# A change to a kernel

A Trainium2 kernel in Tile for eight cores. Each change is traced through the code before it is run; then its result is given, and at the end why.

## The inputs

From the reference program:

~~~python
D_MODEL = 2048
BATCH = 1
SEQ = 512
DEPTH = 2
GRID_W = 64
CTX_LEN = 256
EPS = 1e-6
CHUNK = 128
A_WIDTH = D_MODEL // 2
A_GROUPS = 8
A_GROUP_DIM = A_WIDTH // A_GROUPS
B_HEADS = 8
B_QK_DIM = 64
B_V_DIM = 2 * B_QK_DIM
B_QK_WIDTH = B_HEADS * 2 * B_QK_DIM
B_WIDTH = B_HEADS * B_V_DIM
Q_BLOCK = 128
ROPE_BASE = 10000.0
C_WIDTH = D_MODEL
C_CONV_W = 31
C_PAD = (C_CONV_W - 1) // 2
A_U_END = A_WIDTH
A_V_END = A_U_END + A_WIDTH
A_G_END = A_V_END + A_WIDTH
B_Q_END = A_G_END + B_QK_WIDTH
B_K_END = B_Q_END + B_QK_WIDTH
B_V_END = B_K_END + B_WIDTH
EVEN_IN = B_V_END + B_WIDTH
EVEN_MIX = A_WIDTH + B_WIDTH
ODD_IN = 3 * C_WIDTH
N_EVEN = (DEPTH + 1) // 2
N_ODD = DEPTH // 2
kernel_name = "hybrid_gmlp_diffattn_conformer_prefix_dit"
_first_inputs = setup_float32
~~~

The reference program's inputs, by name, type and shape, before any split over the cores:

~~~text
x: bfloat16 [1, 512, 2048]
c: bfloat16 [1, 2048]
ctx: bfloat16 [1, 256, 2048]
c_ctx: bfloat16 [2048]
e_norm_g: bfloat16 [1, 2048]
e_ada_w: bfloat16 [1, 2048, 6144]
e_ada_b: bfloat16 [1, 6144]
e_w_in: bfloat16 [1, 2048, 7168]
e_a_vnorm_g: bfloat16 [1, 1024]
e_a_ws: bfloat16 [1, 8, 128, 128]
e_a_bs: bfloat16 [1, 8, 128]
e_b_qnorm_g: bfloat16 [1, 64]
e_b_knorm_g: bfloat16 [1, 64]
e_b_lambda: bfloat16 [1, 4, 64]
e_b_onorm_g: bfloat16 [1, 128]
e_w_out: bfloat16 [1, 2048, 2048]
o_norm_g: bfloat16 [1, 2048]
o_ada_w: bfloat16 [1, 2048, 6144]
o_ada_b: bfloat16 [1, 6144]
o_w_in: bfloat16 [1, 2048, 6144]
o_dw_w: bfloat16 [1, 31, 2048]
o_dw_b: bfloat16 [1, 2048]
o_ln_g: bfloat16 [1, 2048]
o_ln_b: bfloat16 [1, 2048]
o_w_out: bfloat16 [1, 2048, 2048]
~~~

## The kernel

This version passes the check below. Parts that the changes do not touch are left out, as marked.

~~~python
import numpy as np
from concourse import bass, mybir
from concourse.libnrt import PhysicalAddress
from concourse.replica_groups import get_dma_mask_from_physical, logical_to_physical_core_id
AF = mybir.ActivationFunctionType
OP = mybir.AluOpType
AX = mybir.AxisListType
BF, F32, F16, I32 = mybir.dt.bfloat16, mybir.dt.float32, mybir.dt.float16, mybir.dt.int32
ALL = ("core_a", "core_b", "hbm")
ENG = {mybir.EngineType.PE, mybir.EngineType.Activation, mybir.EngineType.DVE, mybir.EngineType.Pool, mybir.EngineType.SP}
P = 128
EPS = 1e-6
LAMBDA_INIT = 0.2
def input_shard_spec():
    return {
        "e_norm_g": (None, ALL),
        "e_a_vnorm_g": (None, ALL),
        "e_a_ws": (None, ALL, None, None),
        "e_a_bs": (None, ALL, None),
        "e_w_out": (None, None, ALL),
        "o_norm_g": (None, ALL),
        "o_dw_w": (None, None, ALL),
# ... lines 23 to 27 left out
def rope_tables():
    inv = 10000.0 ** (-np.arange(0, 32, 2, dtype=np.float32) / 32)
    pos = np.arange(512)
    ar = (pos // 64).astype(np.float32)[:, None] * inv[None]
    ac = (pos % 64).astype(np.float32)[:, None] * inv[None]
    ang = np.concatenate([ar, ar, ac, ac], axis=-1).astype(np.float32)
    sign = np.repeat(np.array([-1, 1, -1, 1], np.float32), 16)
    t = np.stack([np.cos(ang), np.sin(ang) * sign], axis=1)
    return np.ascontiguousarray(t.reshape(4, 128, 2, 64).transpose(1, 0, 2, 3).reshape(128, 512)).astype(np.float32)
def kernel(tc, ins, outs):
    nc = tc.nc
    out = outs[0]
    V, S, T, G = nc.vector, nc.scalar, nc.tensor, nc.gpsimd
    sync = nc.sync
    with (
        tc.tile_pool(name="cst", bufs=1) as cst,
        tc.tile_pool(name="big", bufs=1) as big,
        tc.tile_pool(name="ex", bufs=1) as ex,
        tc.tile_pool(name="wk", bufs=2) as wk,
        tc.psum_pool(name="ps", bufs=2) as ps,
    ):
        def psB(name):
            return ps.tile([P, 2, 512], F32, name=name, tag="B", bufs=2)
        def psS(name, dt=F32):
            n = 512 if dt == F32 else 1024
            return ps.tile([P, n], dt, name=name, tag="s", bufs=4)
# ... lines 54 to 56 left out
        def row2(a):
            return a[0].rearrange("(j c) -> j c", c=P)
        def ada_b(dst, src, r0):
            for s in range(3):
                sync.dma_start(out=dst[r0 + 2 * s:r0 + 2 + 2 * s, :],
                               in_=src[0, bass.ds(pid * 256 + s * 2048, 256)].rearrange("(j c) -> j c", c=P))
        sa = cst.tile([32, P], BF, name="sa")
        se = cst.tile([32, P], BF, name="se")
        xrt = big.tile([P, 6, 2048], BF, name="xrt", tag="xr")
# ... lines 66 to 68 left out
        ada = big.tile([P, 3, 16, 256], BF, name="ada", tag="ada")
# ... lines 70 to 72 left out
        idf = cst.tile([P, P], F32, name="idf")
        V.memset(se[:], 0.0)
        w0v = ins["e_w_in"][0].rearrange("(t p) (s c) -> t p s c", p=P, s=7)
        w0a = big.tile([P, 16, 512], BF, name="w0a", tag="w0a")
        def w0a_load(t):
            sync.dma_start(out=w0a[:, t].rearrange("p (s c) -> p s c", s=4), in_=w0v[t][:, 3:7, hd])
# ... lines 79 to 88 left out
        rb = cst.tile([P, 640], BF, name="rb")
        nc.gpsimd.memset(rb[:], 0.0)
        w0s = ins["e_w_in"][0].rearrange("(t p) (s c) -> s p t c", p=P, s=7)
        w0b = big.tile([P, 3, 16, P], BF, name="w0b", tag="w0b")
        sb = cst.tile([P, P], BF, name="sb")
        V.memset(sb[:], 0.0)
        rope = cst.tile([P, 4, 2, 64], F32, name="rope")
        wsr = cst.tile([P, P], BF, name="wsr")
# ... lines 97 to 111 left out
        xo = big.tile([P, 4, 256], BF, name="xo")
        wo0 = big.tile([P, 16, 256], BF, name="wo0")
        gt_ = cst.tile([P, 8], F32, name="gt_")
# ... lines 115 to 131 left out
        def after(tile, c):
            sync.dma_start(out=gt_[:, c:c + 1], in_=tile[:, 0:1])
        a0m = ex.tile([P, 8], F32, name="a0m")
        a0g = ex.tile([P, 8, 8], F32, name="a0g")
        st0m = ex.tile([P, 4], F32, name="st0m")
        st0g = ex.tile([P, 8, 4], F32, name="st0g")
        yam = ex.tile([P, 512], BF, name="yam")
        yag = ex.tile([P, 8, 512], BF, name="yag")
        HS = (slice(0, 256), slice(256, 512))
        YS = (slice(0, 256), slice(256, 384), slice(384, 512))
        YQ = ((0, 1), (2,), (3,))
        ybm = [ex.tile([P, q.stop - q.start], BF, name=f"ybm{q.start}") for q in YS]
        ybt = ex.tile([P, 4096], BF, name="ybt")
        ybg = [ybt[:, 8 * q.start:8 * q.stop].rearrange("p (r f) -> p r f", r=8) for q in YS]
        sh1m = ex.tile([P, 2], F32, name="sh1m")
        sh1g = ex.tile([P, 8, 2], F32, name="sh1g")
        st1m = ex.tile([P, 4], F32, name="st1m")
        st1g = ex.tile([P, 8, 4], F32, name="st1g")
        x1m = [[ex.tile([P, h.stop - h.start], BF, name=f"x1m{h.start}{j}") for j in range(2)] for h in HS]
        x1t_ = ex.tile([P, 8192], BF, name="x1t_")
        x1g = [[x1t_[:, 4096 * h + 2048 * j:4096 * h + 2048 * j + 2048].rearrange("p (r f) -> p r f", r=8) for j in range(2)]
               for h in range(2)]
        st2m = ex.tile([P, 8], F32, name="st2m")
        st2g = ex.tile([P, 8, 8], F32, name="st2g")
        y2m_ = ex.tile([P, 1024], BF, name="y2m_")
# ... lines 157 to 163 left out
        with tc.manual_schedule(engines=ENG), tc.collective(replica_groups=[list(range(8))], shared_outs=[d[:] for d in dests], sems=24) as cc:
            free_sems = list(cc.sems)
            def gather(dst, src):
                s = free_sems.pop()
                n = cc.remote_dma_broadcast_einops(dst, src[:], remote_sem=s, repeat="R p f -> S p R f")
                cc.wait_inc(s, n, acquire=[dst])
# ... lines 170 to 183 left out
            def rsqrt(dst, src, shape, E=V):
                k = "v" if E is V else "g"
                h = wk.tile(shape, F32, name="rs_h", tag="rs_h" + k)
                ti = wk.tile(shape, I32, name="rs_i", tag="rs_i" + k)
                t = wk.tile(shape, F32, name="rs_t", tag="rs_t" + k)
# ... lines 189 to 201 left out
            idb = cst.tile([P, P], BF, name="idb")
            idh = cst.tile([P, P], F16, name="idh")
            V.tensor_copy(idb[:], idf[:])
            V.tensor_copy(idh[:], idf[:])
            onesb = cst.tile([P, P], BF, name="onesb")
            onesf = cst.tile([P, P], F32, name="onesf")
            G.memset(onesb[:], 1.0)
            G.memset(onesf[:], 1.0)
            ssx = cst.tile([P, 6, 2], F32, name="ssx")
            rx = cst.tile([P, 6], F32, name="rx")
            xT = big.tile([P, 16, 768], BF, name="xT", tag="hi")
            def x_T(i):
                for h in range(2):
                    pt = psS("pt", BF)
                    for k in range(8):
                        t = 8 * h + k
                        T.transpose(pt[:, k * P:(k + 1) * P], xr[i][:, t * P:(t + 1) * P], idb[:])
                    (S.copy if h == 0 else V.tensor_copy)(xT[:, 8 * h:8 * h + 8, i * P:(i + 1) * P],
                                                          pt[:].rearrange("p (t c) -> p t c", c=P))
            def x_stats(i):
                for h in range(2):
                    j1 = wk.tile([P, 1024], BF, name="junk1", tag="f2k", bufs=4)
                    xs = xr[i][:, h * 1024:(h + 1) * 1024]
                    if h == 0:
                        S.activation(j1[:], xs, AF.Square, accum_out=ssx[:, i, 0:1])
                    else:
                        V.scalar_tensor_tensor(j1[:], xs, 1.0, xs, op0=OP.mult, op1=OP.mult, accum_out=ssx[:, i, 1:2])
            sac = cst.tile([32, P], F32, name="sac")
# ... lines 230 to 232 left out
            ch = cst.tile([P, 16, 4], F16, name="ch")
            pcv = pc[:, 0:32].rearrange("p (c t) -> p t c", c=2)
            V.tensor_copy(ch[:, :, 0:2], pcv)
            V.tensor_tensor(ch[:, :, 2:4], pcv, ch[:, :, 0:2], op=OP.subtract)
            def ada_mv(w, s, dst, first=True):
                for t in range(16):
                    for j in range(2):
                        T.matmul(dst[:, j * 4:j * 4 + 4], lhsT=w[:, s, t, j * P:(j + 1) * P], rhs=ch[:, t, :],
                                 start=(first and t == 0 and j == 0), stop=(t == 15), skip_group_check=True)
# ... lines 242 to 245 left out
            sm = cst.tile([P, P], F32, name="sm")
            V.tensor_copy(sm[:, 0:8], psm[:, 0:8])
            mb = cst.tile([P, 4, 2], F32, name="mb")
            mg = cst.tile([P, 2, 2], F32, name="mg")
# ... lines 250 to 261 left out
            def bcast_rows_d(vec, name):
                d = wk.tile([P, 2, 512], BF, name=name + "_d", tag="f2k", bufs=4)
                vl = wk.tile([P, 4], F32, name=name + "_l", tag="vl")
                vh = wk.tile([P, 4], BF, name=name + "_h", tag="vh")
                V.tensor_copy(vh[:], vec[:, 0:4])
                for i in range(4):
                    V.tensor_scalar(d[:, 0, i * P:(i + 1) * P], idb[:], vec[:, i:i + 1], None, op0=OP.mult)
                V.tensor_tensor(vl[:], vec[:, 0:4], vh[:], op=OP.subtract)
                for i in range(4):
                    V.tensor_scalar(d[:, 1, i * P:(i + 1) * P], idb[:], vl[:, i:i + 1], None, op0=OP.mult)
                return d
            def bcast_rows_pe(d, name):
                p = psS(name)
                for q in range(2):
                    T.matmul(p[:], lhsT=onesb[:], rhs=d[:, q, :], start=(q == 0), stop=(q == 1))
                return p
            def bcast_rows(vec, name):
                return bcast_rows_pe(bcast_rows_d(vec, name), name)
            def bcast_consts():
# ... lines 281 to 298 left out
                lamt = cst.tile([P, 2, 64], F32, name="lamt")
# ... lines 300 to 302 left out
            bc = cst.tile([P, 512], F32, name="bc")
            bsb = cst.tile([P, P], F32, name="bsb")
            cg = cst.tile([P, 4, 2, 64], F32, name="cg")
            sg = cst.tile([P, 4, 2, 64], F32, name="sg")
            nlam = cst.tile([P, 1], F32, name="nlam")
            def lam_consts(lamt):
                lam2 = cst.tile([P, 2], F32, name="lam2")
                V.tensor_reduce(lam2[:], lamt[:], axis=AX.X, op=OP.add)
                S.activation(lam2[:], lam2[:], AF.Exp)
                V.tensor_tensor(nlam[:], lam2[:, 1:2], lam2[:, 0:1], op=OP.subtract)
                V.tensor_scalar(nlam[:], nlam[:], -LAMBDA_INIT, None, op0=OP.add)
# ... lines 314 to 319 left out
            inv = cst.tile([P, 6], F32, name="inv")
            qa = [psB("qa0"), psB("qa1")]
            sh4 = cst.tile([P, 16, 4], F16, name="sh4")
            def acc(i):
                return qa[i // 2][:, i % 2, :]
            def a_of(t, c):
                r, j = t // 2, t % 2
                return a0g[:, r, j * 2 + c:j * 2 + c + 1]
            def wprime(t):
                o = (t % 4) * 768
                wh, wl = wring[:, o:o + 512], wring[:, o + 512:o + 768]
                V.tensor_scalar(wh, w0a[:, t, :], a_of(t, 0), None, op0=OP.mult)
                V.scalar_tensor_tensor(wl, w0a[:, t, 0:256], a_of(t, 0), wh[:, 0:256], op0=OP.mult, op1=OP.subtract)
                return wh, wl
            def wprime_c(t):
                o = (t % 4) * 384
                wh, wl = wcr[:, o:o + 256], wcr[:, o + 256:o + 384]
                S.activation(wh, w0a[:, t, 128:384], AF.Copy, scale=a_of(t, 1))
                V.scalar_tensor_tensor(wl, w0a[:, t, 128:256], a_of(t, 1), wh[:, 0:128], op0=OP.mult, op1=OP.subtract)
                return wh, wl
            def pass_x(t, rows):
                wh, wl = wp[t]
                for i in rows:
                    T.matmul(acc(i), lhsT=xT[:, t, i * P:(i + 1) * P], rhs=wh, start=(t == 0), stop=False)
                for i in rows:
                    T.matmul(acc(i)[:, 0:256], lhsT=xT[:, t, i * P:(i + 1) * P], rhs=wl, start=False, stop=False)
            def pass_c(u):
                wh, wl = wpc[u]
                for i in range(2):
                    xs = xT[:, u, (4 + i) * P:(5 + i) * P]
                    o = cx[:, i * 256:(i + 1) * 256]
                    T.matmul(o, lhsT=xs, rhs=wh, start=(u == 0 and i == 0), stop=False, skip_group_check=True)
                    T.matmul(o[:, 0:128], lhsT=xs, rhs=wl, start=False, stop=False, skip_group_check=True)
            def sh_w(t, secs):
                for q in secs:
                    w = w0a[:, t, q * P:(q + 1) * P] if q < 4 else w0b[:, q - 4, t, :]
                    T.matmul(pw7[:, q * 4:q * 4 + 4], lhsT=w, rhs=sh4[:, t, :], start=(t == 0 and q == 0), stop=(t == 15),
                             skip_group_check=True)
            shc = cst.tile([P, 7, 2], F32, name="shc")
            shl = cst.tile([P, 7, 2], F32, name="shl")
            sh3p = cst.tile([P, 42 + 125], F16, name="sh3p")
            sh3 = sh3p[:, 0:42].rearrange("p (q c x) -> p q c x", c=2, x=3)
            shr = cst.tile([P, 9 * P], F16, name="shr")
            i3p = cst.tile([P, 18 + 125], F16, name="i3p")
            i3 = i3p[:, 0:18].rearrange("p (i x) -> p i x", x=3)
            ir = cst.tile([P, 6 * P], F16, name="ir")
            rwz = [cst.tile([P, 512], BF, name="rwz")]
            for z in (sh3p, shr, i3p, ir, *rwz):
                G.memset(z[:], 0.0)
            def split3(dst, col, pat):
                h, l = pat
                for x in h:
                    V.tensor_copy(dst(x), col)
                V.tensor_tensor(dst(l), col, dst(h[0]), op=OP.subtract)
            def sh_cols(q0, q1):
                pq = pw7[:, q0 * 4:q1 * 4].rearrange("p (s m c) -> p s m c", m=2, c=2)
                V.tensor_copy(shl[:, q0:q1], pq[:, :, 1, :])
                V.tensor_tensor(shc[:, q0:q1], pq[:, :, 0, :], shl[:, q0:q1], op=OP.add)
                split3(lambda x: sh3[:, q0:q1, :, x], shc[:, q0:q1], ((0, 2), 1))
            def sh_rows(secs, c0):
                pr = psS("psr", F16)
                for n, (q, c) in enumerate(secs):
                    T.transpose(pr[:, n * P:(n + 1) * P], sh3p[:, 6 * q + 3 * c:6 * q + 3 * c + P], idh[:])
                S.copy(shr[0:3, c0:c0 + len(secs) * P], pr[0:3, 0:len(secs) * P])
            def x_rstd():
                t = wk.tile([P, 6], F32, name="xs_t", tag="xs_t")
                V.tensor_tensor(t[:], ssx[:, :, 0], ssx[:, :, 1], op=OP.add)
                V.tensor_scalar(t[:], t[:], 1.0 / 2048, EPS, op0=OP.mult, op1=OP.add)
                rsqrt(rx[:], t[:], [P, 6])
                V.tensor_tensor(inv[:], t[:], rx[:], op=OP.mult)
                split3(lambda x: i3[:, :, x], inv[:], ((0, 1), 2))
            def x_rstd_pe():
                pr = psS("pir", F16)
                for i in range(6):
                    T.transpose(pr[:, i * P:(i + 1) * P], i3p[:, 3 * i:3 * i + P], idh[:])
                S.copy(ir[0:3, :], pr[0:3, 0:6 * P])
            def x_rexp():
                for lo, n, g, r0 in ((0, 4, 4, 0), (16, 2, 2, 4)):
                    v = rexp[:, lo:lo + n * g].rearrange("p (i g) -> p i g", g=g)
                    V.tensor_copy(v, rx[:, r0:r0 + n].unsqueeze(2).broadcast_to([P, n, g]))
                V.scalar_tensor_tensor(r2e[:], rexp[:], 1.0 / 64, rexp[:], op0=OP.mult, op1=OP.mult)
            def x_rstd_b():
                prx = bcast_rows_pe(dhr[0], "prx")
                S.copy(rxb[:], prx[:])
            rexp = cst.tile([P, 20], F32, name="rexp")
            r2e = cst.tile([P, 20], F32, name="r2e")
            rxb = wcr[:, 1536:2560].bitcast(F32)
            LAG = 4
# ... lines 408 to 416 left out
            for t in range(16 + LAG):
# ... lines 418 to 446 left out
                if t == 10:
# ... lines 448 to 451 left out
                    wsT = cst.tile([P, P], BF, name="wsT")
# ... lines 453 to 457 left out
                if t == 10:
                    pg = psS("pg")
                    ada_mv(ada, 2, pg[:, 0:8])
                    gt0 = cst.tile([P, 2], F32, name="gt0")
                    pgv = pg[:, 0:8].rearrange("p (j c) -> p j c", c=4)
                    gtl = cst.tile([P, 2], F32, name="gtl")
# ... lines 464 to 483 left out
            v16 = cst.tile([P, 6, P], F16, name="v16")
            gbg = wcr[:, 2560:3584].bitcast(F32).rearrange("p (i c) -> p i c", i=4)
            ssk = cst.tile([P, 20], F32, name="ssk")
            rk = cst.tile([P, 20], F32, name="rk")
            qn = {}
            def src_qk(i):
                if i < 4:
                    return acc(i)[:, 0:256].rearrange("p (g d) -> p g d", d=64), slice(i * 4, i * 4 + 4)
                j = i - 4
                return cx[:, j * 256:j * 256 + 128].rearrange("p (g d) -> p g d", d=64), slice(16 + 2 * j, 18 + 2 * j)
            def ev_sq(i):
                s, sl = src_qk(i)
                n = s.shape[1]
                sq = wk.tile([P, 4, 64], F32, name="sqk", tag="f1k", bufs=7)
                S.activation(sq[:, 0:n], s, AF.Square)
                V.tensor_reduce(ssk[:, sl], sq[:, 0:n], axis=AX.X, op=OP.add)
            def ev_rs(sl):
                V.tensor_tensor(ssk[:, sl], ssk[:, sl], r2e[:, sl], op=OP.mult)
                V.tensor_scalar(ssk[:, sl], ssk[:, sl], EPS, None, op0=OP.add)
                rsqrt(rk[:, sl], ssk[:, sl], [P, sl.stop - sl.start])
                V.tensor_tensor(rk[:, sl], rk[:, sl], rexp[:, sl], op=OP.mult)
            def ev_qn(i):
                s, sl = src_qk(i)
                n = s.shape[1]
                qn[i] = cst.tile([P, n, 64], F32, name=f"qn{i}")
                V.tensor_tensor(qn[i][:, 0:n], s, rk[:, sl].unsqueeze(2).broadcast_to([P, n, 64]), op=OP.mult)
            def ev_v(i):
                if i < 4:
                    S.activation(v16[:, i, :], acc(i)[:, 256:384], AF.Copy, scale=rx[:, i:i + 1])
                    S.activation(gbg[:, i, :], acc(i)[:, 384:512], AF.Silu, scale=rx[:, i:i + 1])
                    G.tensor_tensor(gbg[:, i, :], gbg[:, i, :], bc[:, 384:512], op=OP.mult)
                else:
                    S.activation(v16[:, i, :], cx[:, (i - 4) * 256 + 128:(i - 4) * 256 + 256], AF.Copy, scale=rx[:, i:i + 1])
            tqs = {}
            def rope1(i):
                ev_qn(i)
                R = wk.tile([P, 4, 64], F32, name="R", tag="f1k", bufs=7)
                Bm = None
                if i < 4:
                    Bm = wk.tile([P, 4, 64], F32, name="Bm", tag="f1k", bufs=7)
# ... lines 524 to 535 left out
            def rope2(i):
                R, Bm = tqs[i]
                tq = wk.tile([P, 640], F16, name="tq", tag="tq", bufs=2)
# ... lines 539 to 548 left out
                G.tensor_tensor(tq[:, 0:P].rearrange("p (g d) -> p g d", d=64), R[:, 2:4], tv[:, kb:kb + 2, 0:64], op=OP.subtract)
            def rope_pe(i, copy=S.copy):
                tq = tqs[i]
                pq = psS("pq", F16)
# ... lines 553 to 562 left out
            ado = big.tile([P, 3, 16, 256], BF, name="ado", tag="ada")
            adov = ins["o_ada_w"][0].rearrange("(t p) (s d) -> s p t d", p=P, s=3)
            for s in (1, 0, 2):
                sync.dma_start(out=ado[:, s], in_=adov[s][:, :, own])
            sync.dma_start(out=xo[:], in_=ins["x"][0].rearrange("(i p) d -> p i d", p=P)[:, :, own])
            sync.dma_start(out=wo0[:], in_=ins["e_w_out"][0].rearrange("(t p) d -> p t d", p=P))
            w1 = big.tile([P, 3, 16, 256], BF, name="w1", tag="xr")
            w1v = ins["o_w_in"][0].rearrange("(t p) (s d) -> s p t d", p=P, s=3)
            att = big.tile([P, 7168], F16, name="att", tag="w0a")
            QT = att[:, 0:1024].rearrange("p (m c) -> p m c", m=2)
            prs = [att[:, 4096 + 768 * i:4864 + 768 * i] for i in range(4)]
            KT = att[:, 1024:2560].rearrange("p (m c) -> p m c", m=2)
            KL = att[:, 2560:4096].rearrange("p (m c) -> p m c", m=2)
            G.memset(att[64:P, 2560:4096], 0.0)
            def fill(dst, q, t0, t1):
                for t in range(t0, t1):
                    T.matmul(dst[:], lhsT=w0bh[:, q - 4, t, :], rhs=xT[:, t, 0:512], start=(t == 0), stop=False)
                if t1 == 16:
                    c0 = 768 + (q - 4) * P
                    T.matmul(dst[:], lhsT=shr[:, c0:c0 + P], rhs=ir[:, 0:512], start=False, stop=True)
# ... lines 583 to 599 left out
            gv = cst.tile([P, 4, P], F32, name="gv")
            ugm = wring[:, 3072:4096].bitcast(F32)
            gsq = wk.tile([P, 4, P], F32, name="gsq", tag="f2k", bufs=4)
            smh = cst.tile([P, 1], F32, name="smh")
            G.tensor_scalar(smh[:], sm[:, 22:23], 0.5, None, op0=OP.mult)
            G.tensor_scalar(bsb[:], bsb[:], 0.5, None, op0=OP.mult)
            rope1(0)
            rope1(1)
            rope2(0)
            for i in range(4):
                S.activation(gv[:, i, :], pv[:, i * P:(i + 1) * P], AF.Gelu, scale=rx[:, i:i + 1])
            pu = psS("pu")
            fill(pu, 4, 0, 10)
# ... lines 613 to 631 left out
            um = wk.tile([P, 512], F32, name="um", tag="f2k", bufs=4)
# ... lines 633 to 639 left out
            sgg = wk.tile([P, 512], F32, name="sgg", tag="f2k", bufs=4)
# ... lines 641 to 648 left out
            th = wk.tile([P, 512], F32, name="th", tag="f2k", bufs=4)
            S.activation(th[:], sgg[:], AF.Tanh, scale=0.5)
            S.preload_act_table_set("natural_log_exp_and_others")
            wo1 = big.tile([P, 16, 256], BF, name="wo1", tag="w0b")
            prs += [wo1[:, 3 * i:3 * i + 3, :].rearrange("p a b -> p (a b)").bitcast(F16) for i in range(2)]
            nl2 = cst.tile([P, 2], F32, name="nl2")
            G.memset(nl2[:, 0:1], 1.0)
            G.tensor_copy(nl2[:, 1:2], nlam[:])
            sums = {}
            def scores_pe(qt, m):
                qs = slice(qt * P, (qt + 1) * P)
                sc = psB("sc")
                for k0, k1, o in ((0, 512, sc[:, 0, :]), (512, 768, sc[:, 1, 0:256])):
                    T.matmul(o, lhsT=QT[:, m, qs], rhs=KT[:, m, k0:k1], start=True, stop=False)
                    T.matmul(o, lhsT=QT[:, m, qs], rhs=KL[:, m, k0:k1], start=False, stop=True)
                return sc[:].rearrange("p a b -> p (a b)")[:, 0:768]
            def scores_ev(qt, m, scf):
                nm = wk.tile([P, 1], F32, name="nm", tag="nm", bufs=4)
                V.tensor_reduce(nm[:], scf, axis=AX.X, op=OP.max, negate=True)
                if m == 0:
                    sums[qt] = wk.tile([P, 2], F32, name="sums", tag="sums", bufs=4)
                S.activation(prs[(qt * 2 + m) % 6], scf, AF.Exp, bias=nm[:], accum_out=sums[qt][:, m:m + 1])
            def scores(qt, m):
                scores_ev(qt, m, scores_pe(qt, m))
            def diag_w(qt, E=V):
                dg = wk.tile([P, 2, P], F16, name="dg", tag="dg")
                rc = wk.tile([P, 2], F32, name="rc", tag="rc", bufs=4)
                V.reciprocal(rc[:], sums[qt][:])
                E.tensor_tensor(rc[:], rc[:], nl2[:], op=OP.mult)
                for m in range(2):
                    E.tensor_scalar(dg[:, m, :], idh[:], rc[:, m:m + 1], None, op0=OP.mult)
                dgs[qt] = dg
            dgs, pps, pos = {}, {}, {}
            osb = {}
            sso = cst.tile([P, 4], F32, name="sso")
            rso = cst.tile([P, 4], F32, name="rso")
            eps_t = cst.tile([P, 1], F32, name="eps_t")
            sgd = cst.tile([P, 1], F32, name="sgd")
            G.memset(eps_t[:], EPS)
            PTs = {}
            def mix_pe(qt):
                pps[qt] = []
                for c in range(2):
                    pp = psS("pp")
                    for kt in range(3 * c, 3 * c + 3):
                        for m in range(2):
                            T.matmul(pp[:, (kt - 3 * c) * P:(kt - 3 * c + 1) * P], lhsT=prs[(qt * 2 + m) % 6][:, kt * P:(kt + 1) * P],
                                     rhs=dgs[qt][:, m, :], start=(m == 0), stop=(m == 1))
                    pps[qt].append(pp)
            def mix_ev(qt, E0, E1):
                PTs[qt] = wk.tile([P, 768], F16, name="PT", tag="PT")
                for c, E in enumerate((E0, E1)):
                    E(PTs[qt][:, c * 384:(c + 1) * 384], pps[qt][c][:, 0:384])
            def pv_pe(qt):
                pos[qt] = psS("po")
                for kt in range(6):
                    T.matmul(pos[qt][:, 0:P], lhsT=PTs[qt][:, kt * P:(kt + 1) * P], rhs=v16[:, kt, :], start=(kt == 0), stop=(kt == 5))
            def pv_ev(qt):
                osb[qt] = wk.tile([P, P], F32, name="osb", tag="osb", bufs=4)
                V.tensor_copy(osb[qt][:], pos[qt][:, 0:P])
            def pv_sq(qt):
                oj = wk.tile([P, P], F32, name="oj", tag="oj")
                S.activation(oj[:], pos[qt][:, 0:P], AF.Square, accum_out=sso[:, qt:qt + 1])
            ybs = {}
            def finish_a(h):
                sl = slice(YQ[h][0], YQ[h][-1] + 1)
                S.activation(rso[:, sl], sso[:, sl], AF.Ln, scale=1.0 / 128, bias=eps_t[:])
                S.activation(rso[:, sl], rso[:, sl], AF.Exp, scale=-0.5)
            def finish_y(h):
                for qt in YQ[h]:
                    ybs[qt] = wk.tile([P, P], BF, name="yb", tag="yb", bufs=4)
                    src = osb[qt][:] if qt < 2 else pos[qt][:, 0:P]
                    V.scalar_tensor_tensor(ybs[qt][:], src, rso[:, qt:qt + 1], gbg[:, qt, :], op0=OP.mult, op1=OP.mult)
            def finish_b(h):
                py = psS("py", BF)
                for i, qt in enumerate(YQ[h]):
                    T.transpose(py[:, i * P:(i + 1) * P], ybs[qt][:], idb[:])
                V.tensor_copy(ybm[h][:], py[:, 0:len(YQ[h]) * P])
                gather(ybg[h], ybm[h])
            vn = cst.tile([P, 4, P], F16, name="vn")
            def gmlp_norm():
                rv = cst.tile([P, 4], F32, name="rv")
                sv0 = cst.tile([P, 4], F32, name="sv0")
                V.tensor_reduce(sv0[:], st0g[:].rearrange("p r i -> p i r"), axis=AX.X, op=OP.add)
                V.tensor_scalar(sv0[:], sv0[:], 1.0 / 1024, EPS, op0=OP.mult, op1=OP.add)
                rsqrt(rv[:], sv0[:], [P, 4], E=G)
                G.tensor_tensor(vn[:], gv[:], rv[:].unsqueeze(2).broadcast_to([P, 4, P]), op=OP.mult)
            def gmlp_mix_pe():
                pmx = psS("pmx")
                for n in range(4):
                    T.matmul(pmx[:, n * P:(n + 1) * P], lhsT=vn[:, n, :], rhs=wsT[:], start=True, stop=True)
                return pmx
            def gmlp_mix(pmx):
                m2 = wk.tile([P, 4, P], F32, name="m2", tag="f2k", bufs=4)
                V.scalar_tensor_tensor(m2[:], pmx[:].rearrange("p (n q) -> p n q", n=4), smh[:],
                                       bsb[:].unsqueeze(1).broadcast_to([P, 4, P]), op0=OP.mult, op1=OP.add)
                return m2
            def gmlp_send(m2, th):
                G.tensor_tensor(yam[:], m2[:].rearrange("p n q -> p (n q)"), th[:], op=OP.mult)
                gather(yag[:], yam)
            m1 = cst.tile([P, 6], F32, name="m1")
            a1 = cst.tile([P, 2], F32, name="a1")
            def odd_ada(s):
                ada_mv(ado, s, po_[:, s * 8:s * 8 + 8])
            def odd_fin():
                pov = po_[:, 0:16].rearrange("p (m c) -> p m c", c=4)
                m1l = cst.tile([P, 4], F32, name="m1l")
                V.tensor_tensor(m1l[:], pov[:, :, 2], sm[:, 10:14], op=OP.add)
                V.tensor_tensor(m1[:, 0:4], pov[:, :, 0], m1l[:], op=OP.add)
                V.scalar_tensor_tensor(a1[:], m1[:, 2:4], 1.0, sm[:, 8:10], op0=OP.add, op1=OP.mult)
            def odd_send():
                G.tensor_copy(sh1m[:], m1[:, 0:2])
                gather(sh1g[:], sh1m)
                for j in range(2):
                    G.tensor_scalar(xa[:, j, :], xoT[:, j, :], a1[:, j:j + 1], None, op0=OP.mult)
                G.tensor_tensor(ga[:], a1[:], gt0[:, 0:2], op=OP.mult)
            def odd_fin2():
                m1l = cst.tile([P, 2], F32, name="m1l2")
                pgv = pog[:, 0:8].rearrange("p (m c) -> p m c", c=4)
                V.tensor_tensor(m1l[:], pgv[:, :, 2], sm[:, 14:16], op=OP.add)
                V.tensor_tensor(m1[:, 4:6], pgv[:, :, 0], m1l[:], op=OP.add)
            ga = cst.tile([P, 2], F32, name="ga")
            id64 = cst.tile([P, 64], BF, name="id64")
            smx = cst.tile([P, 62], F32, name="smx")
            ND = (8, 4)
            def taps_init():
                G.tensor_tensor(id64[:], idb[:, 0:64], idb[:, 64:128], op=OP.add)
                for g in range(2):
                    G.tensor_copy(smx[64 * g:64 * g + 64, :], sm[64 - 64 * g:128 - 64 * g, 32:94])
            def taps(j, E, qs=(0, 1)):
                n = 31 - ND[j]
                shape = [P, n, 64]
                for q in qs:
                    w = (sm[:, 32:94], smx[:, 0:62])[q]
                    w = w.rearrange("p (k j) -> p k j", j=2)[:, ND[j]:31, j]
                    E.tensor_tensor(dgw[:, j, ND[j]:31, q * 64:q * 64 + 64], w.unsqueeze(2).broadcast_to(shape),
                                    id64[:].unsqueeze(1).broadcast_to(shape), op=OP.mult)
            dgw = big.tile([P, 2, 31, P], BF, name="dgw", tag="hi")
            xa = dgw[:].rearrange("p j k c -> p (j k c)")[:, 5888:7936].bitcast(F32).rearrange("p (j c) -> p j c", j=2)
            def warm(n):
                w = psS("warm")
                for _ in range(n):
                    T.matmul(w[:], lhsT=idb[:], rhs=wo0[:, 0:2, :], start=True, stop=True)
# ... lines 792 to 794 left out
            G.tensor_tensor(th[:], th[:], ugm[:], op=OP.add)
            s00 = scores_pe(0, 0)
            s01 = scores_pe(0, 1)
            po_ = psS("po_")
            odd_ada(1)
            warm(2)
            scores_ev(0, 0, s00)
            scores_ev(0, 1, s01)
            S.copy(xoT[:].rearrange("p j c -> p (j c)"), pxo[:])
            sc = scores_pe(1, 0)
            scores_ev(1, 0, sc)
            sc = scores_pe(1, 1)
            odd_ada(0)
            pmx = gmlp_mix_pe()
            diag_w(0)
            scores_ev(1, 1, sc)
            odd_fin()
            sc = scores_pe(2, 0)
            mix_pe(0)
            m2 = gmlp_mix(pmx)
            gmlp_send(m2, th)
            odd_send()
            taps_init()
            taps(0, G, (0,))
            scores_ev(2, 0, sc)
            mix_ev(0, V.tensor_copy, S.copy)
            diag_w(1)
            sc = scores_pe(2, 1)
            mix_pe(1)
            pv_pe(0)
            scores_ev(2, 1, sc)
            pv_ev(0)
            pv_sq(0)
            sc = scores_pe(3, 0)
            scores_ev(3, 0, sc)
            mix_ev(1, V.tensor_copy, S.copy)
            diag_w(2)
            sc = scores_pe(3, 1)
            pv_pe(1)
            mix_pe(2)
            pv_ev(1)
            pv_sq(1)
            finish_a(0)
            scores_ev(3, 1, sc)
            mix_ev(2, V.tensor_copy, S.copy)
            finish_y(0)
            px1 = [psB("px1a"), psB("px1b")]
            def w0(j, hs, src, k0, first, r0=0, r1=8):
                for r in range(r0, r1):
                    T.matmul(px1[j][:, 0, hs], lhsT=wo0[:, k0 + r, j * P:(j + 1) * P], rhs=src[:, r, :],
                             start=(first and r == 0), stop=(not first and r == 7), skip_group_check=True)
            def w0a(j, r0, r1):
                w0(j, slice(0, 512), yag, 0, True, r0, r1)
            def w0b(h):
                for j in range(2):
                    w0(j, YS[h], ybg[h], 8, False)
            def odd_gate_d():
                for j in range(2):
                    G.tensor_scalar(dgt[:, j * P:(j + 1) * P], idf[:], m1[:, 4 + j:5 + j], None, op0=OP.mult)
            def odd_gate():
                pgt = psS("pgt")
                T.matmul(pgt[:, 0:256], lhsT=onesf[:], rhs=dgt[:], start=True, stop=True)
                V.tensor_copy(gtb[:], pgt[:, 0:256])
            sh1b = cst.tile([P, 16], BF, name="sh1b")
            V.tensor_copy(sh1b[:], sh1g[:].rearrange("p r j -> p (r j)"))
            pw1, pog = px1[0][:, 1], px1[1][:, 1]
            shifts = [(q, t) for q in range(6) for t in range(16)]
            def w1shift(n):
                for q, t in shifts[:n]:
                    T.matmul(pw1[:, q:q + 1], lhsT=w1[:, q // 2, t, (q % 2) * P:(q % 2 + 1) * P], rhs=sh1b[:, t:t + 1],
                             start=(t == 0), stop=(t == 15), skip_group_check=True)
                del shifts[:n]
            w0a(0, 0, 2)
            diag_w(3)
            w1shift(16)
            finish_b(0)
            pv_pe(2)
            pv_sq(2)
            finish_a(1)
            mix_pe(3)
            mix_ev(3, V.tensor_copy, S.copy)
            w0a(0, 2, 4)
            pv_pe(3)
            finish_y(1)
            pv_sq(3)
            finish_a(2)
            finish_b(1)
            finish_y(2)
            w0a(0, 4, 7)
            finish_b(2)
            w0a(0, 7, 8)
            w0a(1, 0, 8)
            ada_mv(ado, 2, pog[:, 0:8])
            odd_fin2()
            late = big.tile([P, 12288], BF, name="late", tag="ada")
# ... lines 890 to 895 left out
            shw = cst.tile([P, 6], F32, name="shw")
            w0b(0)
            for h, hs in enumerate(HS):
# ... lines 899 to 901 left out
                for j in range(2):
                    V.scalar_tensor_tensor(x1m[h][j][:], px1[j][:, 0, hs], ga[:, j:j + 1], xa[:, j, hs], op0=OP.mult, op1=OP.add)
                    gather(x1g[h][j], x1m[h][j])
            for j in range(2):
                V.scalar_tensor_tensor(x1b[:, j, :], px1[j][:, 0, :], gt0[:, j:j + 1], xoT[:, j, :], op0=OP.mult, op1=OP.add)
                S.activation(sqx[:, j, :], x1b[:, j, :], AF.Square)
            w1shift(32)
            def proj(dst, s, j, h0=0, h1=2, t0=0, t1=16):
                for h in range(h0, h1):
                    for t in range(t0, t1):
                        r, jj = t % 8, t // 8
                        T.matmul(dst[:, HS[h]], lhsT=w1[:, s, 2 * r + jj, j * P:(j + 1) * P],
                                 rhs=x1g[h][jj][:, r, :], start=(t == 0), stop=(t == 15), skip_group_check=True)
            pa, pb = [psS("pa0")[:], None], [psS("pb0")[:], None]
            proj(pb[0], 1, 0, 0, 1, 0, 8)
            proj(pa[0], 0, 0, 0, 1, 0, 8)
            w1shift(48)
            V.tensor_copy(shw[:], pw1[:, 0:6])
            for i in range(4):
                for j in range(2):
# ... lines 922 to 936 left out
            def glu_b(j, pb):
                tb = wk.tile([P, 512], F32, name="tb", tag="f2k", bufs=4)
                V.tensor_tensor(tb[:], pb, rbc[:], op=OP.mult)
                S.activation(tb[:], tb[:], AF.Sigmoid, bias=shw[:, 2 + j:3 + j])
                return tb
            def glu_a(j, pa):
                ta = wk.tile([P, 512], F32, name="ta", tag="f2k", bufs=4)
                V.tensor_tensor(ta[:], pa, rbc[:], op=OP.mult)
                return ta
            def glu(j, ta, tb):
                V.scalar_tensor_tensor(yp[j][:, 15:527], ta[:], shw[:, j:j + 1], tb[:], op0=OP.add, op1=OP.mult)
            def rows_t(vecs, n, name, z, E):
                pt = psS(name + "t", BF)
                for q in range(n):
                    T.transpose(pt[:, q * P:(q + 1) * P], vecs[:, 2 * q:2 * q + P], idb[:])
                E(rwz[z][0:2, 0:n * P], pt[0:2, 0:n * P])
                return rwz[z]
            def rows_b(rw, n, name):
                p = psS(name)
                T.matmul(p[:, 0:n * P], lhsT=onesb[:], rhs=rw[:, 0:n * P], start=True, stop=True)
                return p
            def pairs(name):
                p = cst.tile([P, 8 + 126], BF, name=name)
                G.memset(p[:], 0.0)
                return p, p[:, 0:8].rearrange("p (q x) -> p q x", x=2)
            def hilo(dst, src, E=V):
                E.tensor_copy(dst[:, :, 0], src)
                E.tensor_tensor(dst[:, :, 1], src, dst[:, :, 0], op=OP.subtract)
            cvb = late[:, 5120:6144].rearrange("p (j c) -> p j c", j=2)
            sqc = late[:, 6144:7168].rearrange("p (j c) -> p j c", j=2)
            accs = [late[:, 0:1024].bitcast(F32), late[:, 2048:3072].bitcast(F32)]
            yx = [late[:, 10304 + 288 * j:10304 + 288 * j + 286] for j in range(2)]
            def cross(j, E0, E1):
                for i, E in enumerate((E0, E1)):
                    E(yx[j][64 * i:64 * i + 64, :], yp[j][64 - 64 * i:128 - 64 * i, 256 * i:256 * i + 286])
            def tap_w(j, k):
                return sm[:, 32 + 2 * k + j:33 + 2 * k + j]
            def conv_dve(j, k0, k1):
                for k in range(k0, k1):
                    if k == 0:
                        V.tensor_scalar(accs[j], yp[j][:, k:k + 512], tap_w(j, k), sm[:, 20 + j:21 + j], op0=OP.mult, op1=OP.add)
                    else:
                        V.scalar_tensor_tensor(accs[j], yp[j][:, k:k + 512], tap_w(j, k), accs[j], op0=OP.mult, op1=OP.add)
            def conv(j, pc):
                for k in range(ND[j], 31):
                    for i in range(2):
                        r = slice(64 * i, 64 * i + 64)
                        for g in range(2):
                            y = yp[j][r, 256 * i + k:256 * i + k + 256] if g == i else yx[j][r, k:k + 256]
                            q = 0 if g == i else 64
                            T.matmul(pc[64 * g:64 * g + 64, i, 0:256], lhsT=dgw[r, j, k, q:q + 64], rhs=y,
                                     start=(k == ND[j]), stop=(k == 30), tile_position=(64 * i, 64 * g))
            def conv_ev(j, pc):
                for h in range(2):
                    hs = slice(h * 256, (h + 1) * 256)
                    V.tensor_tensor(cvb[:, j, hs], pc[:, h, 0:256], accs[j][:, hs], op=OP.add)
                    S.activation(sqc[:, j, hs], cvb[:, j, hs], AF.Square)
            def ln_stats():
                pst2 = psS("pst2")
                for q, src in enumerate((cvb, sqc)):
                    for i in range(4):
                        for j in range(2):
                            T.matmul(pst2[:, q * 4 + i:q * 4 + i + 1], lhsT=src[:, j, i * P:(i + 1) * P], rhs=onesk[:, 0:1],
                                     start=(j == 0), stop=(j == 1))
                V.tensor_copy(st2m[:], pst2[:, 0:8])
                gather(st2g[:], st2m)
            sgt = late[:, 7168:8192].rearrange("p (j c) -> p j c", j=2)
            def gate(h):
                hs = HS[h]
                n = hs.stop - hs.start
                for j in range(2):
                    tg = wk.tile([P, n], F32, name="tg", tag="f2k", bufs=4)
                    V.tensor_tensor(tg[:], pgh[h][:, j, hs], rbc[:, hs], op=OP.mult)
                    S.activation(sgt[:, j, hs], tg[:], AF.Silu, bias=shw[:, 4 + j:5 + j])
            def ln_c(i, pm):
                c = slice(i * P, (i + 1) * P)
                z = wk.tile([P, 2, P], F32, name="z", tag="f2k", bufs=4)
                V.tensor_tensor(z[:], cvb[:, :, c], pm[:, c].unsqueeze(1).broadcast_to([P, 2, P]), op=OP.subtract)
                return z
            def ln_z(i, pr, z):
                c = slice(i * P, (i + 1) * P)
                V.tensor_tensor(z[:], z[:], pr[:, c].unsqueeze(1).broadcast_to([P, 2, P]), op=OP.mult)
                for j in range(2):
                    S.activation(z[:, j], z[:, j], AF.Silu, scale=sm[:, 16 + j:17 + j], bias=sm[:, 18 + j:19 + j])
                return z
            def ln_y(i, z):
                V.tensor_tensor(y2m[i].rearrange("p (j c) -> p j c", j=2), z[:], sgt[:, :, i * P:(i + 1) * P], op=OP.mult)
                gather(y2g[i], y2m[i])
            def final(i):
                pf = psS("pf")
                for t in range(16):
                    c0 = (t % 2) * P
                    T.matmul(pf[:, 0:256], lhsT=y2g[i][:, t // 2, c0:c0 + P], rhs=wo1[:, t, :], start=(t == 0), stop=(t == 15))
                tf = wk.tile([P, 256], F32, name="tf", tag="f2k", bufs=4)
                V.tensor_tensor(tf[:], pf[:, 0:256], gtb[:], op=OP.mult)
                V.tensor_tensor(og[i][:, 0], tf[:], x1r[:, i, :], op=OP.add)
# ... lines 1033 to 1035 left out
            s1 = cst.tile([P, 4], F32, name="s1")
            V.tensor_reduce(s1[:], st1g[:].rearrange("p r i -> p i r"), axis=AX.X, op=OP.add)
            V.tensor_scalar(s1[:], s1[:], 1.0 / 2048, EPS, op0=OP.mult, op1=OP.add)
            r1 = cst.tile([P, 4], F32, name="r1")
# ... lines 1040 to 1044 left out
            onesk = cst.tile([P, 1], BF, name="onesk")
# ... lines 1046 to 1075 left out
            def gates(n):
                for h, j, t in todo[:n]:
                    proj(pgh[h][:, j, :], 2, j, h, h + 1, t, t + 1)
                del todo[:n]
# ... lines 1080 to 1082 left out
            s2 = cst.tile([P, 8], F32, name="s2")
            var = cst.tile([P, 4], F32, name="var")
            r2 = cst.tile([P, 4], F32, name="r2")
# ... lines 1086 to 1123 left out
~~~

## The check

Each version is built for the chip and then run in the instruction-level simulator with its race detector on. The run must end, and the outputs must be finite and agree with the reference within bounds. A version can fail by a data race, a semaphore race, a deadlock, NaN or inf, wrong values, a read of memory that it has not written, or a refusal by the build. The simulator fills memory that was never written with NaN and refuses most reads of bytes that still belong to an earlier tile. Tile gives a tile its slot at its first write; tiles of one tag take their slots in the order in which the code first writes them, while other ready work may be reordered; a deadlock over slots is found when the kernel is built.

## Change 1, to the kernel above

~~~diff
--- before.py
+++ after.py
@@ -651,9 +651,8 @@
             S.preload_act_table_set("natural_log_exp_and_others")
             wo1 = big.tile([P, 16, 256], BF, name="wo1", tag="w0b")
             prs += [wo1[:, 3 * i:3 * i + 3, :].rearrange("p a b -> p (a b)").bitcast(F16) for i in range(2)]
-            nl2 = cst.tile([P, 2], F32, name="nl2")
-            G.memset(nl2[:, 0:1], 1.0)
-            G.tensor_copy(nl2[:, 1:2], nlam[:])
+            idn = cst.tile([P, P], F32, name="idn")
+            G.tensor_scalar(idn[:], idf[:], nlam[:], None, op0=OP.mult)
             sums = {}
             def scores_pe(qt, m):
                 qs = slice(qt * P, (qt + 1) * P)
@@ -670,16 +669,17 @@
                 S.activation(prs[(qt * 2 + m) % 6], scf, AF.Exp, bias=nm[:], accum_out=sums[qt][:, m:m + 1])
             def scores(qt, m):
                 scores_ev(qt, m, scores_pe(qt, m))
-            def diag_w(qt, E=V):
+            def diag_w(qt, E=None):
                 dg = wk.tile([P, 2, P], F16, name="dg", tag="dg")
                 rc = wk.tile([P, 2], F32, name="rc", tag="rc", bufs=4)
                 V.reciprocal(rc[:], sums[qt][:])
-                E.tensor_tensor(rc[:], rc[:], nl2[:], op=OP.mult)
-                for m in range(2):
-                    E.tensor_scalar(dg[:, m, :], idh[:], rc[:, m:m + 1], None, op0=OP.mult)
+                V.tensor_scalar(dg[:, 0, :], idh[:], rc[:, 0:1], None, op0=OP.mult)
+                if E is S:
+                    S.activation(dg[:, 1, :], idn[:], AF.Copy, scale=rc[:, 1:2])
+                else:
+                    V.tensor_scalar(dg[:, 1, :], idn[:], rc[:, 1:2], None, op0=OP.mult)
                 dgs[qt] = dg
             dgs, pps, pos = {}, {}, {}
-            osb = {}
             sso = cst.tile([P, 4], F32, name="sso")
             rso = cst.tile([P, 4], F32, name="rso")
             eps_t = cst.tile([P, 1], F32, name="eps_t")
@@ -695,17 +695,14 @@
                             T.matmul(pp[:, (kt - 3 * c) * P:(kt - 3 * c + 1) * P], lhsT=prs[(qt * 2 + m) % 6][:, kt * P:(kt + 1) * P],
                                      rhs=dgs[qt][:, m, :], start=(m == 0), stop=(m == 1))
                     pps[qt].append(pp)
-            def mix_ev(qt, E0, E1):
-                PTs[qt] = wk.tile([P, 768], F16, name="PT", tag="PT")
-                for c, E in enumerate((E0, E1)):
-                    E(PTs[qt][:, c * 384:(c + 1) * 384], pps[qt][c][:, 0:384])
+            def mix_ev(qt, c, E):
+                if c == 0:
+                    PTs[qt] = wk.tile([P, 768], F16, name="PT", tag="PT")
+                E(PTs[qt][:, c * 384:(c + 1) * 384], pps[qt][c][:, 0:384])
             def pv_pe(qt):
                 pos[qt] = psS("po")
                 for kt in range(6):
                     T.matmul(pos[qt][:, 0:P], lhsT=PTs[qt][:, kt * P:(kt + 1) * P], rhs=v16[:, kt, :], start=(kt == 0), stop=(kt == 5))
-            def pv_ev(qt):
-                osb[qt] = wk.tile([P, P], F32, name="osb", tag="osb", bufs=4)
-                V.tensor_copy(osb[qt][:], pos[qt][:, 0:P])
             def pv_sq(qt):
                 oj = wk.tile([P, P], F32, name="oj", tag="oj")
                 S.activation(oj[:], pos[qt][:, 0:P], AF.Square, accum_out=sso[:, qt:qt + 1])
@@ -717,8 +714,7 @@
             def finish_y(h):
                 for qt in YQ[h]:
                     ybs[qt] = wk.tile([P, P], BF, name="yb", tag="yb", bufs=4)
-                    src = osb[qt][:] if qt < 2 else pos[qt][:, 0:P]
-                    V.scalar_tensor_tensor(ybs[qt][:], src, rso[:, qt:qt + 1], gbg[:, qt, :], op0=OP.mult, op1=OP.mult)
+                    V.scalar_tensor_tensor(ybs[qt][:], pos[qt][:, 0:P], rso[:, qt:qt + 1], gbg[:, qt, :], op0=OP.mult, op1=OP.mult)
             def finish_b(h):
                 py = psS("py", BF)
                 for i, qt in enumerate(YQ[h]):
@@ -751,10 +747,10 @@
             def odd_ada(s):
                 ada_mv(ado, s, po_[:, s * 8:s * 8 + 8])
             def odd_fin():
-                pov = po_[:, 0:16].rearrange("p (m c) -> p m c", c=4)
-                m1l = cst.tile([P, 4], F32, name="m1l")
-                V.tensor_tensor(m1l[:], pov[:, :, 2], sm[:, 10:14], op=OP.add)
-                V.tensor_tensor(m1[:, 0:4], pov[:, :, 0], m1l[:], op=OP.add)
+                pov = po_[:, 0:24].rearrange("p (m c) -> p m c", c=4)
+                m1l = cst.tile([P, 6], F32, name="m1l")
+                V.tensor_tensor(m1l[:], pov[:, :, 2], sm[:, 10:16], op=OP.add)
+                V.tensor_tensor(m1[:], pov[:, :, 0], m1l[:], op=OP.add)
                 V.scalar_tensor_tensor(a1[:], m1[:, 2:4], 1.0, sm[:, 8:10], op0=OP.add, op1=OP.mult)
             def odd_send():
                 G.tensor_copy(sh1m[:], m1[:, 0:2])
@@ -762,11 +758,6 @@
                 for j in range(2):
                     G.tensor_scalar(xa[:, j, :], xoT[:, j, :], a1[:, j:j + 1], None, op0=OP.mult)
                 G.tensor_tensor(ga[:], a1[:], gt0[:, 0:2], op=OP.mult)
-            def odd_fin2():
-                m1l = cst.tile([P, 2], F32, name="m1l2")
-                pgv = pog[:, 0:8].rearrange("p (m c) -> p m c", c=4)
-                V.tensor_tensor(m1l[:], pgv[:, :, 2], sm[:, 14:16], op=OP.add)
-                V.tensor_tensor(m1[:, 4:6], pgv[:, :, 0], m1l[:], op=OP.add)
             ga = cst.tile([P, 2], F32, name="ga")
             id64 = cst.tile([P, 64], BF, name="id64")
             smx = cst.tile([P, 62], F32, name="smx")
@@ -797,47 +788,46 @@
             s01 = scores_pe(0, 1)
             po_ = psS("po_")
             odd_ada(1)
-            warm(2)
+            odd_ada(2)
             scores_ev(0, 0, s00)
             scores_ev(0, 1, s01)
             S.copy(xoT[:].rearrange("p j c -> p (j c)"), pxo[:])
-            sc = scores_pe(1, 0)
-            scores_ev(1, 0, sc)
-            sc = scores_pe(1, 1)
+            s10 = scores_pe(1, 0)
+            scores_ev(1, 0, s10)
+            s11 = scores_pe(1, 1)
             odd_ada(0)
             pmx = gmlp_mix_pe()
             diag_w(0)
-            scores_ev(1, 1, sc)
-            odd_fin()
-            sc = scores_pe(2, 0)
-            mix_pe(0)
+            scores_ev(1, 1, s11)
             m2 = gmlp_mix(pmx)
             gmlp_send(m2, th)
+            s20 = scores_pe(2, 0)
+            mix_pe(0)
+            mix_ev(0, 0, S.copy)
+            scores_ev(2, 0, s20)
+            diag_w(1)
+            s21 = scores_pe(2, 1)
+            mix_pe(1)
+            scores_ev(2, 1, s21)
+            mix_ev(0, 1, V.tensor_copy)
+            odd_fin()
             odd_send()
             taps_init()
             taps(0, G, (0,))
-            scores_ev(2, 0, sc)
-            mix_ev(0, V.tensor_copy, S.copy)
-            diag_w(1)
-            sc = scores_pe(2, 1)
-            mix_pe(1)
+            s30 = scores_pe(3, 0)
             pv_pe(0)
-            scores_ev(2, 1, sc)
-            pv_ev(0)
-            pv_sq(0)
-            sc = scores_pe(3, 0)
-            scores_ev(3, 0, sc)
-            mix_ev(1, V.tensor_copy, S.copy)
+            mix_ev(1, 0, S.copy)
+            mix_ev(1, 1, S.copy)
+            scores_ev(3, 0, s30)
             diag_w(2)
-            sc = scores_pe(3, 1)
+            s31 = scores_pe(3, 1)
             pv_pe(1)
             mix_pe(2)
-            pv_ev(1)
+            pv_sq(0)
             pv_sq(1)
-            finish_a(0)
-            scores_ev(3, 1, sc)
-            mix_ev(2, V.tensor_copy, S.copy)
-            finish_y(0)
+            scores_ev(3, 1, s31)
+            mix_ev(2, 0, V.tensor_copy)
+            mix_ev(2, 1, V.tensor_copy)
             px1 = [psB("px1a"), psB("px1b")]
             def w0(j, hs, src, k0, first, r0=0, r1=8):
                 for r in range(r0, r1):
@@ -856,36 +846,34 @@
                 T.matmul(pgt[:, 0:256], lhsT=onesf[:], rhs=dgt[:], start=True, stop=True)
                 V.tensor_copy(gtb[:], pgt[:, 0:256])
             sh1b = cst.tile([P, 16], BF, name="sh1b")
-            V.tensor_copy(sh1b[:], sh1g[:].rearrange("p r j -> p (r j)"))
-            pw1, pog = px1[0][:, 1], px1[1][:, 1]
+            pw1 = px1[0][:, 1]
             shifts = [(q, t) for q in range(6) for t in range(16)]
             def w1shift(n):
                 for q, t in shifts[:n]:
                     T.matmul(pw1[:, q:q + 1], lhsT=w1[:, q // 2, t, (q % 2) * P:(q % 2 + 1) * P], rhs=sh1b[:, t:t + 1],
                              start=(t == 0), stop=(t == 15), skip_group_check=True)
                 del shifts[:n]
-            w0a(0, 0, 2)
-            diag_w(3)
-            w1shift(16)
-            finish_b(0)
             pv_pe(2)
+            finish_a(0)
+            diag_w(3, S)
+            finish_y(0)
             pv_sq(2)
             finish_a(1)
             mix_pe(3)
-            mix_ev(3, V.tensor_copy, S.copy)
-            w0a(0, 2, 4)
+            w0a(0, 0, 3)
+            mix_ev(3, 0, V.tensor_copy)
+            mix_ev(3, 1, S.copy)
+            finish_b(0)
+            finish_y(1)
             pv_pe(3)
-            finish_y(1)
             pv_sq(3)
             finish_a(2)
             finish_b(1)
+            V.tensor_copy(sh1b[:], sh1g[:].rearrange("p r j -> p (r j)"))
+            w0a(0, 3, 8)
             finish_y(2)
-            w0a(0, 4, 7)
             finish_b(2)
-            w0a(0, 7, 8)
             w0a(1, 0, 8)
-            ada_mv(ado, 2, pog[:, 0:8])
-            odd_fin2()
             late = big.tile([P, 12288], BF, name="late", tag="ada")
             gtb = late[:, 8192:8704].bitcast(F32)
             dgt = late[:, 8704:9216].bitcast(F32)
~~~

### Trace

**Step 1. Inventory, in the diff's order.**
- `nl2` goes. `idn` (cst, [P,P] F32) is written by `G.tensor_scalar` from `idf` and `nlam`.
- `diag_w` scales `idh` by `rc[:,0:1]` and `idn` by `rc[:,1:2]`, the second on V or S. `osb` goes.
- `mix_ev(qt, c, E)` does one half per call. `pv_ev` goes, and `finish_y` always reads `pos[qt]` (PSUM tag "s").
- `odd_fin` covers 24 columns of `po_`, `sm[:, 10:16]` and all six columns of `m1`. `odd_fin2` goes.
- The main sequence swaps `warm(2)` for `odd_ada(2)` and reorders the scores, mix and pv calls. `gmlp_send` now precedes `mix_pe(0)`, and `odd_fin` and `odd_send` come later.
- Tail: `pog` goes, and the `sh1b` copy moves later. `w0a` is split 0..3, 3..8. `diag_w(3, S)` is new, `finish_b(0)` is later, and the line `w1shift(16)` is removed, as are `ada_mv(ado, 2, pog...)` and `odd_fin2()`.

**Step 2. Are the `idn` operands legal and written?** `idf` and `nlam` are both F32 in SBUF, and the removed `G.tensor_copy(nl2[:, 1:2], nlam[:])` read `nlam` at the same point. The only writer of `idn` stands before `diag_w(0)`. The weights come out as diag(1/sum0) and diag(nlam/sum1), the same product as before. `S.activation(..., AF.Copy, scale=rc[:, 1:2])` takes a per-partition pointer scale, which the Trainium skill's page on ScalarE allows. SBUF shrinks: 512 bytes are added and four `osb` slots of 512 bytes leave.

**Step 3. Does `po_` hold three ada groups in one bank?** `ada_mv` sets `start` only at t==0, j==0, so each of the three calls clears the bank's bits once. The order is s=1 (columns 8..15), s=2 (16..23), s=0 (0..7). Each group has issued its 32 matmuls before the next `start`, and the Trainium skill's PSUM page says `first_mm` clears bits and not data, so finished columns survive. `pov` is then [P,6,4], `pov[:, :, 2]` is [P,6], and `sm[:, 10:16]` is the old 10:14 joined to 14:16. Each V instruction has at most one PSUM input. `m1[:, 4:6]` has its writer before `odd_gate_d`.

**Step 4. Tag "s", four slots: can PE wait for ever?**
- `pxo` is freed by the `S.copy` into `xoT`.
- After `mix_pe(0)` the live tiles are `po_`, `pmx`, pp00, pp01.
- `mix_pe(1)` needs two slots. `gmlp_mix` on V frees `pmx`, and `mix_ev(0, 0, S.copy)` frees pp00; neither waits for `mix_pe(1)`.
- Live is then `po_`, pp01, pp10, pp11. `mix_ev(0, 1, V.tensor_copy)` and `odd_fin` free two. V reaches them after the max of s21, which PE computes before `mix_pe(1)`.
- `pv_pe(0)` and `pv_pe(1)` take two. The two `mix_ev(1, ...)` calls on S free two for `mix_pe(2)`. Live: po0, po1, pp20, pp21.
- `mix_ev(2, 0)` and `mix_ev(2, 1)` free two; `pv_pe(2)` takes one, leaving one free.
- `mix_pe(3)` needs a second slot, from `finish_y(0)`. That needs `finish_a(0)` on S, after `pv_sq(0)` and `pv_sq(1)`, all without `mix_pe(3)`.
- `finish_b(0)`, `pv_pe(3)`, `finish_b(1)` and `finish_b(2)` follow with slots to spare.

No cycle appears here.

**Step 5. Tag "B", two slots, and the other rings.** s20 takes s10's slot after the exp of s10, s21 that of s11, and so on. `px1a` follows s30 and `px1b` follows s31, each freed by its `scores_ev`. `prs[0]`, rewritten by `scores_ev(3, 0)`, was read by `mix_pe(0)`, earlier on PE and ordered by Tile. Tag "dg" has two slots: `diag_w(2)` waits for `mix_pe(0)` and `diag_w(3)` for `mix_pe(1)`, both issued. Gathers still pop semaphores in the order yag, sh1g, ybg 0, 1, 2.

**Step 6. Does the moved `sh1b` copy precede its reader?** Its readers are the `w1shift` calls. The first remaining one is `w1shift(32)` after the `x1b` loop, well behind the copy. That ordering is closed, but the removed call itself needs counting.

**Step 7. Is every column of `pw1` still accumulated?** `shifts = [(q, t) for q in range(6) for t in range(16)]` has 96 entries, and each call ends with `del shifts[:n]`. Before the change the calls were 16 + 32 + 48 = 96, exactly all of them. After it the printed calls are 32 and 48.
- `w1shift(32)`: first entry (0,0), last (1,15); columns 0 and 1.
- `w1shift(48)`: first (2,0), middle (3,8), last (4,15); columns 2, 3, 4.
- Left in the list: (5,0) to (5,15), never issued before the read.

The next line is `V.tensor_copy(shw[:], pw1[:, 0:6])`, which reads column 5. Does anything else write it? `pw1 = px1[0][:, 1]` is the second bank of `px1a`. The `w0` matmuls go to `px1[j][:, 0, hs]`, the first bank, and `pog` was in `px1[1]`. Lines 890 to 895 and 899 to 901 are left out and not altered; the old count already sums to 96 without them, and nothing printed suggests a further `w1shift` there.

**Step 8. What does column 5 hold at that read?** The slot of `px1a` earlier held a scores tile, whose matmul wrote `sc[:, 1, 0:256]`. Column 5 of that second bank, one of columns 0 to 255, therefore holds old scores. No matmul of `px1a` has written column 5, so those bytes still belong to the earlier tile. By the check, the simulator refuses such a read. If it went through, `shw[:, 5:6]` would feed the Silu bias in `gate` at j = 1 with a wrong value, but the refusal comes first.

**Step 9. Remaining places.** `late` (tag "ada") waits for the last `ado` reader, now `odd_ada(0)`, which is earlier than before. `finish_y` reads `pos` in PSUM with `rso` and `gbg` in SBUF, one PSUM tensor, legal on V. These close.

**Step 10. Weighing.** The reordering holds together on slots, banks and semaphores. The dropped `w1shift(16)` was not replaced, so 16 of the 96 shift matmuls are missing, and the copy into `shw` reads a column that the tile never wrote, on every schedule. The forecast is a refused read of memory still holding another tile's data. Wrong values would be the fallback if the read were let through.

Verdict before the run: it reads memory that it has not written, or goes out of bounds (chance of passing: 4 in 100).

### Result

The version read memory that it had not written, or went out of bounds.

~~~text
concourse.bass_interp.WorkerFailure: Worker process crashed during simulation: 1 (exit code 1), 2 (exit code 1), 3 (exit code 1), 4 (exit code 1), 5 (exit code 1), 6 (exit code 1), 8 (exit code 1)
Worker 1 raised RuntimeError: Attempt to read data for psum tensor px1a_1649 (id: 56) accessed memory that's potentially conflicting with
- sc_1589 (line 50, id: 50)
(The other workers' errors are in this exception's `raised`, and on stderr.)
~~~

## Trying a fix

Steps 7 and 8 found this fault: Worker 1's read of px1a_1649 (id: 56) is the copy into shw, whose column 5 still belongs to sc_1589 (line 50, id: 50). Only 80 of 96 shift matmuls run. The repair restores w1shift(16) behind the moved sh1b copy, where ada_mv stood.

~~~diff
--- before.py
+++ after.py
@@ -875,4 +875,5 @@
             finish_b(2)
             w0a(1, 0, 8)
+            w1shift(16)
             late = big.tile([P, 12288], BF, name="late", tag="ada")
             gtb = late[:, 8192:8704].bitcast(F32)
~~~

The calls again sum to 16 + 32 + 48 = 96, so all six columns are complete before the copy into shw. sh1b is written before the restored call, and TensorE only waits for a gather that every core has already issued. The second bank of px1a receives no other matmul, and no new slot is needed. The risk left is a fault in the reordered mix or pv calls, or in left-out lines, that the crash hid. Chance of passing: 90 in 100.

The patched version passed the check.

The patched version passed, which confirms the missing 16 matmuls as the only fault that the check met. It was not run on a chip. The patch cures the fault and gives up nothing of the change: the restored call stays behind the moved `sh1b` copy. The forecast's "a gather that every core has already issued" is too strong: each core issues it earlier in its own program, and a peer may lag, so the wait is finite but not already met.

## Why change 1 failed

The deciding rule is the check's refusal of reads of bytes that still belong to an earlier tile. Before the change, three calls that together emptied `shifts` protected the copy into `shw`.

A chip would be harmed as well (not run): the Trainium skill's PSUM page says a starting matmul clears bits and not data, so old scores would reach `shw[:, 5:6]`, the Silu bias of `gate` at j = 1.

The trace in hindsight. Step 7 decided the case and holds, and step 8 named the earlier owner as a scores tile, which the message confirms.

Step 7 leaned partly on left-out lines that stand before the read. Its argument from the old total makes a further call there improbable but does not exclude it, since a slice past the end of the list is merely short. The refused read, and the pass of the patched version with one more `w1shift` call and nothing else, agree with its count.

The failing version reached simulation, so the build found no slot cycle, which agrees with step 4. The patched version ran to the end with the reordered scores, mix and pv calls in place, which agrees with steps 3, 5 and 9 too.

To carry over. When a change deletes or moves a call that consumes part of a shared work list, such as `shifts` with `del shifts[:n]`, add up the counts of the remaining calls against the list's length before the first read of the full result.
